# A change to a kernel

A Trainium2 kernel in raw Bass. Each change is traced through the code before it is run; then its result is given, and at the end why.

## The inputs

From the reference program:

~~~python
D_MODEL = 1024
BATCH = 1
SEQ = 1024
DEPTH = 2
GRID_W = 64
EPS = 1e-6
A_HEADS = 8
A_HEAD_DIM = D_MODEL // 16
A_WIDTH = A_HEADS * A_HEAD_DIM
CONV_WIDTH = 3
B_GROUPS = 4
B_GROUP_DIM = D_MODEL // 8
B_WIDTH = B_GROUPS * B_GROUP_DIM
EVEN_IN = 4 * A_WIDTH + 2 * B_WIDTH
EVEN_MIX = A_WIDTH + B_WIDTH
HEAD_DIM = 128
N_HEADS = D_MODEL // HEAD_DIM
N_KV_HEADS = N_HEADS // 4
Q_WIDTH = N_HEADS * HEAD_DIM
KV_WIDTH = N_KV_HEADS * HEAD_DIM
ODD_IN = 2 * Q_WIDTH + 2 * KV_WIDTH
ROPE_THETA = 10000.0
Q_BLOCK = 128
N_EVEN = (DEPTH + 1) // 2
N_ODD = DEPTH // 2
DEPTH_2 = 1
D_MIX = 2 * D_MODEL
D_POOL = D_MIX // 2
D_MLSTM = D_MIX - D_POOL
POOL_WINDOWS = (2, 4, 8, 16)
N_POOL_GROUPS = len(POOL_WINDOWS)
POOL_GROUP_DIM = D_POOL // N_POOL_GROUPS
N_HEADS_2 = 4
HEAD_DIM_2 = D_MLSTM // N_HEADS_2
QKV_BLOCK = 4
N_QKV_BLOCKS = D_MLSTM // QKV_BLOCK
CONV_WIDTH_2 = 5
CHUNK = 128
N_DIRS = 2
NEG_INF = -1e30
_drawn_inputs = setup_inputs
def setup_inputs(seed=0):
    out = dict(first_inputs(seed))
    for name, value in second_inputs(seed + 1).items():
        if name != "x":
            out[name + "_2"] = value
    return out
def setup_inputs(seed=0):
    import zlib
    import numpy as np
    out = dict(_drawn_inputs(seed))
    spreads = {}
    factors = {'norm_odd': 8.0, 'q_gain': 8.0, 'k_gain': 8.0, 'conv_b_2': 4.996}
    for name, (base, spread) in spreads.items():
        noise = np.random.default_rng([zlib.crc32(name.encode()), seed]).standard_normal(out[name].shape)
        drawn = base * np.exp(spread * noise) if base else spread * noise
        out[name] = __import__('jax').numpy.asarray(drawn.astype(out[name].dtype))
    for name, factor in factors.items():
        out[name] = (out[name] * factor).astype(out[name].dtype)
    return out
~~~

## The kernel

This version passes the check below. Parts that the changes do not touch are left out, as marked.

~~~python
from contextlib import ExitStack
import numpy as np
import concourse.bass as bass
from concourse import mybir
P = 128
S = 1024
D = 1024
KT = D // P
HALF = 512
EPS = 1e-6
F32 = mybir.dt.float32
F32R = mybir.dt.float32r
# ... lines 13 to 22 left out
PAD = 8
MH = 4
MD = 256
VE = MD + 1
CH = S // P
NDIR = 2
# ... lines 29 to 31 left out
BASE = np.cumsum([0, EVEN_IN, EVEN_OUT, ODD_IN, ODD_OUT, SEC_IN, SEC_OUT]).tolist()
# ... lines 33 to 35 left out
HI_SLOT = (0, 1, 4, 5, 6, 7, 2, 3) + tuple(range(KT, 2 * KT))
# ... lines 37 to 44 left out
def linker(eng, step):
    count = {}
    def link(instruction, semaphore=None):
        semaphore = step if semaphore is None else semaphore
        instruction.then_inc(semaphore, 1)
        count[id(semaphore)] = count.get(id(semaphore), 0) + 1
        eng.wait_ge(semaphore, count[id(semaphore)])
    def signal(semaphore):
        eng.sem_inc(semaphore, 1)
        count[id(semaphore)] = count.get(id(semaphore), 0) + 1
    return link, signal
def build(nc, x_t, weight_units, channel_params, ident_in, dft_d, dft_s, rope, edge, block_mask,
          qkv_blocks, gate_w, gate_b, pool_w, reset_mask, out):
    ctx = ExitStack()
    with ctx:
        def sem(name):
            return ctx.enter_context(nc.semaphore(name))
# ... lines 62 to 73 left out
        at = [-(-nc.sbuf_base // 32) * 32]
        def keep(name, shape, dt=F32):
            tensor = nc.alloc_sbuf_tensor_at(name, shape, dt, offset=at[0])
            size = 4
            for n in shape[1:]:
                size *= n
            at[0] += -(-size // 32) * 32
            assert at[0] <= nc.sbuf_usable_end, name
            return tensor
# ... lines 83 to 91 left out
        w_hi = keep("w_hi", [P, 2, KT * P], F32R)
        w_lo = keep("w_lo", [P, 2, KT * P], F32R)
        def col(name, i=0):
            return par[:, PARAMS[name] + i:PARAMS[name] + i + 1]
# ... lines 96 to 98 left out
        phase_start = at[0]
# ... lines 100 to 109 left out
        at[0] = phase_start
# ... lines 111 to 125 left out
        at[0] = op_start
# ... lines 127 to 135 left out
        at[0] = rest_start
# ... lines 137 to 144 left out
        assert at[0] <= rstd_start
        at[0] = rest_start
# ... lines 147 to 154 left out
        at[0] = op_start + 4 * S * (2 * KT - 4)
# ... lines 156 to 159 left out
        assert at[0] <= phase_start
        at[0] = phase_start
        u_rows = keep("u_rows", [P, KT, S + 4])
        c_rows = keep("c_rows", [P, KT, S])
# ... lines 164 to 167 left out
        y_d_start = at[0]
        y_d = keep("y_d", [P, 2, S])
        pw_sb = keep("pw_sb", [P, 2, 2, MD])
        gate_rows = keep("gate_rows", [16, S])
        at[0] = op_start
        kw_t = keep("kw_t", [P, 2, 2, S])
# ... lines 174 to 179 stand in the diff
        assert at[0] <= phase_start
        h_tok = [nc.alloc_sbuf_tensor_at(f"h_tok{h}", [P, CH, MD], F32, offset=phase_start + 8 * h * S)
                 for h in range(MH)]
        at[0] = phase_start + 4 * KT * (2 * S + 4)
# ... lines 184 to 186 left out
        g_tok = keep("g_tok", [P, CH, 32])
# ... lines 188 to 194 left out
        rows_start = at[0]
        i_row = keep("i_row", [36, S])
        f_row = keep("f_row", [36, S])
        assert at[0] <= y_d_start
        at[0] = phase_start + 4 * KT * (2 * S + 4)
        b_row = keep("b_row", [36, S])
        a_row = keep("a_row", [36, S])
        at[0] = y_d_start + 4 * 2 * S
# ... lines 203 to 205 left out
        end_row = keep("end_row", [36, CH])
        dec_tmp = keep("dec_tmp", [36, CH])
        dec_row = keep("dec_row", [36, CH])
        at[0] = rows_start
# ... lines 210 to 222 stand in the diff
        acc_f = keep("acc_f", [P, S])
        pair = [ctx.enter_context(nc.psum_tensor(f"pair{i}", [P, S], F32)) for i in range(2)]
        aux = ctx.enter_context(nc.psum_tensor("aux", [P, 4 * HALF], F32))
        consts, par_in = sem("consts"), sem("par_in")
# ... lines 227 to 230 left out
        w_split = sem("w_split")
        w_half = sem("w_half")
        w_first = sem("w_first")
        unit_done = sem("unit_done")
# ... lines 235 to 241 left out
        hi_ready, op_ready = sem("hi_ready"), sem("op_ready")
        x_stored = sem("x_stored")
        y_in = [sem(f"y_in{i}") for i in range(KT)]
        y_made = sem("y_made")
# ... lines 246 to 265 left out
        zp_scaled, mz_scaled = sem("zp_scaled"), sem("mz_scaled")
# ... lines 267 to 273 left out
        bm_loaded, bm_ready = sem("bm_loaded"), sem("bm_ready")
        prep_done, prep_act, ones_made = sem("prep_done"), sem("prep_act"), sem("ones_made")
        st_done, e_ready, wt_made = sem("st_done"), sem("e_ready"), sem("wt_made")
        a_done, b_done = sem("a_done"), sem("b_done")
        kw_ready, upd_done, state_ready, acp_ready, h_done = (
            sem("kw_ready"), sem("upd_done"), sem("state_ready"), sem("acp_ready"), sem("h_done"))
        ht_read = sem("ht_read")
        bn_ready, rh_ready, ln_done, ht_done = sem("bn_ready"), sem("rh_ready"), sem("ln_done"), sem("ht_done")
        bd_made, m_done, num_done, shift_ready, skip_ready = (
            sem("bd_made"), sem("m_done"), sem("num_done"), sem("shift_ready"), sem("skip_ready"))
# ... lines 284 to 287 left out
        def wait_job(eng, job):
            eng.wait_ge(unit_done, last_unit(job) + 1)
        OP0 = {"even": 0, "y1": KT, "odd": 2 * KT, "y2": 3 * KT, "in": 4 * KT, "y3": 5 * KT}
        UNIT0 = {"even": BASE[0], "y1": BASE[1], "odd": BASE[2], "y2": BASE[3], "in": BASE[4], "y3": BASE[5]}
        Y0 = {"y1": 0, "y2": KT, "y3": 2 * KT}
        Y_DRAM = {"y1": y1_dram, "y2": y2_dram, "y3": y3_dram}
        THROUGH = {"y1": KT - 2, "y2": KT - 1, "y3": 2 * KT - 2}
        STORED = {"y1": (0, 0), "y2": (3, 3), "y3": (7, 6)}
        def stored(layer, n):
            return 16 * (STORED[layer][n % 2] + n // 2 + 1)
        def back(layer, k):
# ... lines 299 to 304 stand in the diff
            return (pair[1][:, 0:HALF], pair[1][:, HALF:S], aux[:, 0:HALF], aux[:, HALF:S],
                    pair[0][:, 0:HALF], pair[0][:, HALF:S])[n]
        PREP = 6
        FIRST_PREP = (0, 1, 2, 4, 5, 3)
        def prep_bank(h, n):
            if h >= 1 or n in (0, 2):
                return aux[:, 0:S]
            return pair[0][:, :] if n == 5 else aux[:, S:2 * S]
# ... lines 313 to 324 stand in the diff
        @block.sync
        def _(sp):
            loaded = [0]
            def weights_to(n):
                for u in range(loaded[0], min(n, UNITS)):
                    if u >= 3:
                        sp.wait_ge(w_split, u - 2)
# ... lines 332 to 338 left out
            def store_y(layer, n, buf):
                if n < THROUGH[layer]:
                    sp.wait_ge(y_made, Y0[layer] + n + 1)
                    sp.dma_start(Y_DRAM[layer][n], buf[:, n % 2, :]).then_inc(y_stored[n % 2], 16)
            def load_y(layer, k, buf, slots):
                sp.wait_ge(y_stored[k % 2], stored(layer, k))
                if k >= slots:
                    sp.wait_ge(op_ready, OP0[layer] + k - slots + 1)
                sp.dma_start(buf[:, k % slots, :], Y_DRAM[layer][k]).then_inc(y_in[k % KT], 16)
# ... lines 348 to 370 left out
            sp.wait_ge(unit_done, BASE[2])
            sp.dma_start(rope_sb[:, :, :], rope).then_inc(rope_in, 16)
            for h in range(HEADS):
                weights_to(min(BASE[2] + 11 + 2 * h, BASE[3] + 3))
                store_y("y2", h, y_b)
                if h == HEADS - 2:
                    sp.wait_ge(unit_done, BASE[3])
# ... lines 378 to 383 left out
            sp.wait_ge(op_ready, OP0["y2"] + KT)
# ... lines 385 to 412 left out
            sp.wait_ge(y_made, Y0["y3"] + KT)
# ... lines 414 to 448 left out
            def load_mz(h):
                for t in range(2):
                    if h >= 1:
                        sp.wait_ge(y_made, Y0["y3"] + KT + 2 * h + t - 1)
                    sp.dma_start(mz_sb[:, t, :], mz_dram[2 * h + t]).then_inc(mz_in[t], 16)
            sp.wait_ge(unit_done, BASE[5])
# ... lines 455 to 459 left out
            def store_head(h):
                for t in range(2):
                    store_y("y3", KT + 2 * h + t, out_e)
# ... lines 463 to 465 left out
            for k in range(2):
                load_y("y3", k, xf, KT)
            store_head(0)
            sp.wait_ge(wt_made, NDIR * MH)
            for k in range(6, KT):
                sp.wait_ge(y_stored[k % 2], stored("y3", k))
                sp.dma_start(bm_b[:, k - 6, :], y3_dram[k]).then_inc(y_in[k], 16)
            sp.wait_ge(ht_done, 4)
            for k in range(2, 4):
                load_y("y3", k, xf, KT)
            store_head(1)
            sp.wait_ge(ht_done, 6)
# ... lines 478 to 485 stand in the diff
                if k < 6:
                    sp.wait_ge(op_ready, OP0["y3"] + KT + k + 1)
                elif k == 6:
                    sp.wait_ge(ht_done, 2 * MH)
                sp.dma_start(xf[:, k, :], x2_dram[k]).then_inc(x_loaded[k], 16)
# ... lines 491 to 493 left out
            for half in range(2):
                cols = slice(half * HALF, (half + 1) * HALF)
                for k in range(KT):
                    sp.wait_ge(out_made, KT * half + k + 1)
                    sp.dma_start(out[k][:, cols], xf[:, k, cols]).then_inc(out_stored[k % 2], 16)
# ... lines 499 to 501 left out
        def _(pool):
            def split(u):
                if u == 0:
                    pool.wait_ge(w_first, 16)
                    pool.tensor_copy(w_hi[:, 0, 0:HALF], w_raw[:, 0, 0:HALF]).then_inc(w_half, 1)
                    pool.wait_ge(w_half, 1)
                    pool.tensor_tensor(w_lo[:, 0, 0:HALF], w_raw[:, 0, 0:HALF], w_hi[:, 0, 0:HALF],
                                       ALU.subtract).then_inc(w_half, 1)
                    pool.wait_ge(w_loaded[0], 16)
                    pool.tensor_copy(w_hi[:, 0, HALF:S], w_raw[:, 0, HALF:S]).then_inc(w_hi_done, 1)
                    pool.wait_ge(w_hi_done, 1)
                    pool.tensor_tensor(w_lo[:, 0, HALF:S], w_raw[:, 0, HALF:S], w_hi[:, 0, HALF:S],
                                       ALU.subtract).then_inc(w_split, 1)
                    return
                pool.wait_ge(w_loaded[u % 3], 16 * (u // 3 + 1))
                if u >= 2:
                    pool.wait_ge(unit_done, u - 1)
                    pool.wait_ge(w_split, u - 1)
                pool.tensor_copy(w_hi[:, u % 2, :], w_raw[:, u % 3, :]).then_inc(w_hi_done, 1)
                pool.wait_ge(w_hi_done, u + 1)
                pool.tensor_tensor(w_lo[:, u % 2, :], w_raw[:, u % 3, :], w_hi[:, u % 2, :],
                                   ALU.subtract).then_inc(w_split, 1)
            def mask(h):
                pool.wait_ge(bm_loaded, 32 * (h + 1))
                for d in range(NDIR):
                    rows = bm_b[:, d, :].rearrange("p (c s) -> p c s", c=CH)
# ... lines 528 to 539 left out
        def _(pe):
            def unit(u, job, hi, lo, layer, kt0=0, wait_operand=False, first=True, last=True, slots=None):
                pe.wait_ge(w_split, u + 1)
                if first and job >= 2:
                    pe.wait_ge(pair_free[job % 2], job // 2)
                acc = pair[job % 2]
                for k in range(KT):
                    if wait_operand:
                        pe.wait_ge(op_ready, OP0[layer] + kt0 + k + 1)
                    mm = unit_tile(u, job, hi, lo, k, kt0, first, last, slots)
                mm.then_inc(unit_done, 1)
            def unit_tile(u, job, hi, lo, k, kt0=0, first=True, last=True, slots=None):
                acc = pair[job % 2]
                khi = slots[kt0 + k] if slots else kt0 + k
                wh = w_hi[:, u % 2, k * P:(k + 1) * P]
                wl = w_lo[:, u % 2, k * P:(k + 1) * P]
                for n, (w, x, kx) in enumerate(((wh, hi, khi), (wh, lo, kt0 + k), (wl, hi, khi))):
                    for half in range(2):
                        cols = slice(half * HALF, (half + 1) * HALF)
                        mm = pe.matmul(acc[:, cols], w, x[:, kx, cols],
# ... lines 560 to 577 stand in the diff
                           acc=None):
                pe.wait_ge(w_split, u + 1)
                pe.wait_ge(pair_free[u % 2], u // 2)
                for k in range(begun, KT):
                    pe.wait_ge(hi_ready, OP0[layer] + k + 1)
                    high_products(u, k, hi, slots[k], acc)
                pe.wait_ge(w_split, u + 2)
                pe.wait_ge(pair_free[(u + 1) % 2], (u + 1) // 2)
                if free is not None:
                    free()
                for k in range(KT // 2):
                    high_products(u + 1, k, hi, slots[k])
                for k in range(KT):
                    pe.wait_ge(op_ready, OP0[layer] + k + 1)
                    mm = low_products(u, k, lo, last, acc)
                mm.then_inc(unit_done, 1)
                if between is not None:
                    between()
                for k in range(KT // 2, KT):
                    high_products(u + 1, k, hi, slots[k])
                for k in range(KT):
                    mm = low_products(u + 1, k, lo, last)
                mm.then_inc(unit_done, 1)
            def norm_stats(n, acc, o):
                pe.wait_ge(acc_ready, (KT - 1) * (n + 1))
                for half in range(2):
                    cols = slice(half * HALF, (half + 1) * HALF)
                    mm = pe.matmul(o[:, cols], ones[:, :], acc[:, cols], start=True, stop=True)
                mm.then_inc(stat_done, 1)
            def half_products(u, job, half, hi, lo, kt0, first, last, between=None):
                cols = slice(half * HALF, (half + 1) * HALF)
                for k in range(KT):
                    wh = w_hi[:, u % 2, k * P:(k + 1) * P]
                    wl = w_lo[:, u % 2, k * P:(k + 1) * P]
                    slot = HI_SLOT[kt0 + k]
                    for n, (w, x) in enumerate(((wh, hi[:, slot, cols]), (wh, lo[:, kt0 + k, cols]),
# ... lines 614 to 619 left out
            def half_stats(half, acc, last, o):
# ... lines 621 to 623 left out
                pe.matmul(o[:, cols], ones[:, :], last[:, cols], start=False, stop=True).then_inc(stat_done, 1)
            def last_pair(u, job, hi, lo):
                pe.wait_ge(w_split, u + 1)
                pe.wait_ge(pair_free[job % 2], job // 2)
                half_products(u, job, 0, hi, lo, 0, True, False)
                pe.wait_ge(w_split, u + 2)
                half_products(u + 1, job, 0, hi, lo, KT, False, True).then_inc(half_done, 1)
# ... lines 631 to 634 left out
                half_products(u + 1, job, 1, hi, lo, KT, False, True).then_inc(half_done, 1)
# ... lines 636 to 639 left out
            for k in range(KT + LAG):
                if k < KT:
                    if k == KT // 2:
                        pe.wait_ge(w_split, 1)
                    pe.wait_ge(op_ready, k + 1)
                    mm = unit_tile(0, 0, op_hi, op_lo, k)
                    if k == KT - 1:
                        mm.then_inc(unit_done, 1)
                if k >= LAG:
                    if k == LAG:
                        pe.wait_ge(w_split, 2)
                    mm = unit_tile(1, 1, op_hi, op_lo, k - LAG)
            mm.then_inc(unit_done, 1)
            norm_stats(0, acc_a, aux[:, 0:S])
            def fft_channels(j):
# ... lines 655 to 659 left out
                else:
                    pe.wait_ge(y_made, 2 * j - 1)
# ... lines 662 to 696 left out
            for g in range(KV_HEADS):
                unit(BASE[2] + 2 * g, BASE[2] + 2 * g, opb_hi, opb_lo, "odd", wait_operand=(g == 0))
# ... lines 699 to 711 left out
            def piece(h, which, c, quarters):
# ... lines 713 to 715 left out
                if quarters[0] == 0:
                    pe.wait_ge(w_split, u + 1)
# ... lines 718 to 725 left out
                if quarters[-1] == 3:
                    mm.then_inc(bg_done if c == 0 else unit_done, 1)
# ... lines 728 to 801 left out
            for t in range(QT * HEADS):
# ... lines 803 to 809 left out
                if h == HEADS - 1 and i >= QT - 2:
                    if i == QT - 2:
                        pe.wait_ge(w_split, BASE[3] + 1)
                        pe.wait_ge(exp_done, QT * HEADS - 1)
                    for k in ((0, 1, 2) if i == QT - 2 else (3, 4)):
                        pe.wait_ge(hi_ready, OP0["y2"] + k + 1)
# ... lines 816 to 847 left out
            for t in range(KT):
                unit(BASE[4] + t, BASE[4] + t, op_hi, op_lo, "in", wait_operand=(t == 0))
# ... lines 850 to 854 left out
            for g in range(4):
                for i in range(4):
# ... lines 857 to 859 left out
                    if i >= 2:
# ... lines 861 to 863 left out
                        if 2 * g + m >= 1:
                            pe.wait_ge(y_made, Y0["y3"] + 2 * g + m)
# ... lines 866 to 887 left out
            def prepare(h, n):
# ... lines 889 to 896 left out
                if h >= 1 and n == 0:
                    pe.wait_ge(wt_made, NDIR * h)
                    if h >= 3:
                        pe.wait_ge(ht_read, 2 * (h - 2))
# ... lines 901 to 935 left out
            def inside(h, m):
# ... lines 937 to 945 left out
                pe.matmul(pair[0][:, d * HALF:d * HALF + VE], kw_t[:, h % 2, d, c * P:(c + 1) * P],
                          v_tok[:, h % 2, c, :], start=True, stop=True).then_inc(a_done, 1)
            inside(0, 0)
            for h in range(MH):
                for m in range(NDIR * CH):
                    n, d = m // 2, m % 2
                    c = n if d == 0 else CH - 1 - n
                    ks = NDIR * (CH - 1) * h + m
                    if n >= 1:
                        pe.wait_ge(state_ready, NDIR * ((CH - 1) * h + n - 1) + d + 1)
                        if ks > NDIR + 1:
                            pe.wait_ge(num_done, ks - NDIR - 1)
                        for i in range(2):
                            mm = pe.matmul(pair[1][:, d * HALF:d * HALF + VE],
                                           c_rows[:, 2 * h + i, c * P:(c + 1) * P], state[:, d, i, :],
# ... lines 961 to 964 left out
                    elif h + 1 < MH:
                        inside(h + 1, 0)
                    if n < CH - 1:
                        pe.wait_ge(kw_ready, ks + 1)
                        if ks >= 1:
# ... lines 970 to 976 stand in the diff
                        prepare(h + 1, m)
                    if h + 1 < MH and m == SCORES_AT:
                        head_scores(h + 1)
                    if h >= 1 and m in TURN_AT[h]:
                        if m == TURN_AT[h][0]:
                            pe.wait_ge(wt_made, NDIR * min(h + 2, MH))
                        else:
                            pe.wait_ge(ht_read, 2 * h - 1)
                        turn_head(h - 1, TURN_AT[h].index(m), aux[:, 0:S])
            def turn_last():
                pe.wait_ge(ht_read, 2 * (MH - 1))
# ... lines 988 to 993 left out
                    mm.then_inc(ht_done, 1)
            def scan_read():
                pe.wait_ge(num_done, NDIR * (CH - 1) * MH)
# ... lines 997 to 1004 stand in the diff
        def _(act):
            link, signal = linker(act, act_step)
            def norm_squares(n, x, sq, acc, x0):
                for k in range(KT):
                    act.wait_ge(x_done, x0 + k + 1)
                    square(n, k, x, sq, acc)
            def square(n, k, x, sq, acc):
                if k >= 3:
                    act.wait_ge(acc_ready, (KT - 1) * n + k - 2)
                link(act.activation(acc[:, :] if k == 0 else sq[:, k % 2, :], x[:, k, :], ACT.Square),
                     sq_ready)
            def gained(k, x, gain, hi):
                link(act.activation(hi[:, k, :], x[:, k, :], ACT.Copy, scale=col(gain, k)), hi_ready)
            def norm_ahead(bias=eps_col):
                link(act.activation(ln_ahead[:, :], bias[:, :], ACT.Ln, bias=bias[:, :]))
            def norm_rstd(count, sums, rstd, bias=eps_col):
                act.wait_ge(stat_done, count)
# ... lines 1022 to 1028 stand in the diff
                if k < THROUGH[layer]:
                    act.wait_ge(y_in[k % KT], back(layer, k))
                else:
                    act.wait_ge(y_made, Y0[layer] + k + 1)
                link(act.activation(hi[:, k if slot is None else slot, :], src, ACT.Copy), hi_ready)
# ... lines 1034 to 1040 left out
            for j in range(AB):
# ... lines 1042 to 1045 left out
                link(act.activation(bu[:, :, :].rearrange("p a b -> p (a b)"), pair[u % 2][:, :],
                                     ACT.Copy), bu_ready)
                signal(pair_free[u % 2])
                wait_job(act, u + 1)
                if j >= 1:
                    act.wait_ge(y_made, 2 * j)
                link(act.activation(ax_sb[:, :], pair[(u + 1) % 2][:, :], ACT.Copy), ax_ready)
# ... lines 1053 to 1060 left out
                link(act.activation(full[:, 0:HALF_SET], sets[:, 0:HALF_SET], ACT.Copy))
                for k1 in range(HALF_SET, RADIX):
                    link(act.activation(full[:, k1, :, 1:P], sets[:, RADIX - k1, :, P - 1:0:-1], ACT.Copy))
                link(act.activation(full[:, HALF_SET:RADIX, :, 0], sets[:, RADIX - HALF_SET:0:-1, :, 0], ACT.Copy),
# ... lines 1065 to 1074 left out
            act.wait_ge(op_ready, OP0["y1"] + KT)
# ... lines 1076 to 1081 left out
            act.wait_ge(op_ready, OP0["odd"] + KT)
# ... lines 1083 to 1203 left out
            def log_sigmoid():
# ... lines 1205 to 1207 left out
                link(act.activation(t_row[:, :], t_row[:, :], ACT.Exp, scale=-1.0))
                link(act.activation(t_row[:, :], t_row[:, :], ACT.Ln, bias=ones[0:36, 0:1]), row_act)
            def gate_factors():
                d0, d1 = slice(0, MH), slice(32, 32 + MH)
                act.wait_ge(row_dve, 1)
                link(act.activation(b_row[d0, :], t_row[d0, :], ACT.Exp, scale=-1.0))
                link(act.activation(b_row[d1, :], reversed_row(t_row[d1, :]), ACT.Exp, scale=-1.0))
# ... lines 1215 to 1222 left out
            def take(h, n):
                act.wait_ge(prep_done, PREP * h + (FIRST_PREP.index(n) if h == 0 else n) + 1)
                if h >= 2 and n == 0:
                    act.wait_ge(a_done, NDIR * CH * (h - 1))
                    act.wait_ge(upd_done, NDIR * (CH - 1) * (h - 1))
                src = prep_bank(h, n)
# ... lines 1229 to 1232 left out
                elif n < 4:
                    act.wait_ge(ones_made, 1)
                    dst = v_tok[:, b, chunks, 0:MD]
                    src = src.rearrange("p (c d) -> p c d", c=4)
                else:
                    dst = k_tok[:, b, chunks, :].rearrange("p c d -> p (c d)")
                link(act.activation(dst, src, ACT.Copy), prep_act)
            def weigh_keys(h, m):
# ... lines 1241 to 1250 stand in the diff
                if q == 0:
                    act.wait_ge(gt_ready, 1)
                if c == 0:
                    act.wait_ge(bm_ready, NDIR * h + d + 1)
                r = MH * d + h
                cols = slice(c * P, (c + 1) * P)
                link(act.activation(bm_b[:, d, cols], bm_b[:, d, cols], ACT.Exp,
                                     bias=g_tok[:, c, r:r + 1]), e_ready)
            def head_factor(h):
                act.wait_ge(bn_ready, h + 1)
                link(act.activation(rstd_h[:, :], bn2[:, h % 2, :, 1], ACT.Ln, bias=eps_col[:, :]))
                link(act.activation(rstd_h[:, :], rstd_h[:, :], ACT.Exp, scale=-0.5), rh_ready)
# ... lines 1263 to 1272 left out
            def norm_step(h, c):
                if c == 0:
                    act.wait_ge(shift_ready, h + 1)
                link(act.activation(h_tok[h][:, c, :], h_tok[h][:, c, :], ACT.Identity,
                                     bias=shift_h[:, c:c + 1], scale=rstd_h[:, c:c + 1]))
                if c == CH - 1:
# ... lines 1279 to 1287 stand in the diff
                n, d = m // 2, m % 2
                g = NDIR * CH * h + m
                act.wait_ge(a_done, g + 1)
                if g >= 4:
                    act.wait_ge(h_done, g - 3)
# ... lines 1293 to 1306 stand in the diff
                        head_factor(h - 1)
                    if h >= 1 and m in LN_AT[h]:
                        for c in LN_AT[h][m]:
                            norm_step(h - 1, c)
                    if h >= 1 and m in SKIP_AT[h]:
                        out_skip(h - 1, SKIP_AT[h].index(m))
                    if h == LAST and m in EARLY_HI:
# ... lines 1314 to 1326 left out
            act.wait_ge(upd_done, NDIR * (CH - 1) * MH)
            for k in range(KT, 2 * KT):
                y3_hi(k)
            for k in range(KT - 1):
                act.wait_ge(x_done, 2 * KT + k + 1)
                square(3, k, xf, sq_f, acc_f)
            act.wait_ge(acc_ready, (KT - 1) * 3 + KT - 3)
            for half in range(2):
                cols = slice(half * HALF, (half + 1) * HALF)
                act.wait_ge(x_done, 3 * KT + half)
                link(act.activation(sq_f[:, (KT - 1) % 2, cols], xf[:, KT - 1, cols], ACT.Square), sq_ready)
# ... lines 1338 to 1343 left out
        def _(dve):
# ... lines 1345 to 1347 left out
            def gained_low(k, x, gain, op0, hi, lo):
                dve.wait_ge(hi_ready, op0 + k + 1)
                link(dve.scalar_tensor_tensor(out=lo[:, k, :], in0=x[:, k, :], scalar=gain,
                                              in1=hi[:, k, :], op0=ALU.mult, op1=ALU.subtract), op_ready)
            def low(k, full, op0, hi=None, lo=None):
                dve.wait_ge(hi_ready, op0 + k + 1)
# ... lines 1354 to 1447 left out
            def add_residual(unit0, k, x):
                job = unit0 + k
                wait_job(dve, job)
                src = aux[:, 0:S] if job == BASE[3] else pair[job % 2][:, :]
# ... lines 1452 to 1495 left out
            def q_token_half(h, c):
# ... lines 1497 to 1499 left out
                else:
                    dve.wait_ge(unit_done, u + 1)
# ... lines 1502 to 1506 left out
            def z_token_half(h, c):
# ... lines 1508 to 1510 left out
                else:
                    dve.wait_ge(unit_done, u + 1)
# ... lines 1513 to 1612 left out
            for t in range(KT):
# ... lines 1614 to 1620 left out
                acc = conv_acc[:, t % 2, 0:S]
# ... lines 1622 to 1629 left out
            for g, w in enumerate(WINDOWS):
                left = (w - 1) // 2
                right = w - 1 - left
                for i in range(2):
                    n = 2 * g + i
                    token_scaled(BASE[4] + 8 + 4 * g + i, pool_pad[:, PAD:PAD + S])
                    src, length, span, b = pool_pad[:, :], S + 2 * PAD, 1, 0
                    while span < w:
# ... lines 1638 to 1640 left out
                        src, b, span = conv_acc[:, b, :], 1 - b, 2 * span
# ... lines 1642 to 1651 left out
                for i in range(2):
# ... lines 1653 to 1656 left out
                    if n >= 2:
                        dve.wait_ge(y_stored[n % 2], stored("y3", n - 2))
# ... lines 1659 to 1666 left out
            def mixer_gate(t):
                if t < 2:
                    dve.wait_ge(y_stored[t], stored("y3", KT - 2 + t))
# ... lines 1670 to 1734 left out
            def add_parts(h, m):
                n, d = m // 2, m % 2
                g = NDIR * CH * h + m
                ks = NDIR * (CH - 1) * h + m
                c = n if d == 0 else CH - 1 - n
                r = MH * d + h
                if n < CH - 1:
                    dve.wait_ge(upd_done, ks + 1)
# ... lines 1743 to 1751 left out
                if n >= 1:
                    dve.wait_ge(b_done, ks - 1)
                    link(dve.scalar_tensor_tensor(out=num, in0=pair[1][:, d * HALF:d * HALF + VE],
                                                scalar=g_tok[:, c, 8 + r:9 + r], in1=num,
                                                op0=ALU.mult, op1=ALU.add), num_done)
            def denominators(h, n):
                den = num_a[:, n % 2, :, MD]
# ... lines 1759 to 1762 left out
            def statistics(h, c, last):
                link(dve.bn_stats(bn6[:, c, :], h_tok[h][:, c, :]))
                link(dve.bn_aggr(bn2[:, h % 2, c, :], bn6[:, c, :]))
                if last:
                    signal(bn_ready)
            def divide(h, n, d):
                c = n if d == 0 else CH - 1 - n
                num = num_a[:, n % 2, d, 0:MD]
# ... lines 1771 to 1773 left out
                else:
                    link(dve.scalar_tensor_tensor(out=h_tok[h][:, c, :], in0=num,
                                           scalar=small[:, 1, d:d + 1], in1=h_tok[h][:, c, :],
                                           op0=ALU.mult, op1=ALU.add), h_done)
                    if h >= LAST - 1:
                        statistics(h, c, n == CH - 1 and d == 1)
            def norm_shift(h):
                dve.wait_ge(rh_ready, h + 1)
                link(dve.scalar_tensor_tensor(out=shift_h[:, :], in0=bn2[:, h % 2, :, 0], scalar=-1.0, in1=rstd_h[:, :],
                                              op0=ALU.mult, op1=ALU.mult), shift_ready)
            def out_gain(h, i, src):
# ... lines 1785 to 1806 stand in the diff
                for n in range(CH):
                    add_parts(h, NDIR * n)
                    if n >= 1:
                        divide(h, n - 1, 1)
                    elif h >= 1:
                        divide(h - 1, CH - 1, 1)
# ... lines 1813 to 1820 stand in the diff
                    denominators(h, n)
                    divide(h, n, 0)
# ... lines 1823 to 1850 stand in the diff
                dve.wait_ge(x_loaded[k], 48)
                link(dve.scalar_tensor_tensor(out=xf[:, k, :], in0=xf[:, k, :], scalar=col("final_norm", k),
                                       in1=rstd_f[:, :], op0=ALU.mult, op1=ALU.mult))
            residual(0)
            residual(1)
            for k in range(KT):
                if k >= 1:
                    accumulate(3, k - 1, sq_f, acc_f)
                if k < KT - 1:
                    add_residual(BASE[5], k, xf)
                if k + 2 < KT:
                    residual(k + 2)
            def last_sum(half):
                cols = slice(half * HALF, (half + 1) * HALF)
                dve.wait_ge(half_done, half + 1)
                link(dve.tensor_tensor(xf[:, KT - 1, cols], pair[(BASE[5] + KT - 1) % 2][:, cols],
                                       xf[:, KT - 1, cols], ALU.add), x_done)
            def final(half, k):
                cols = slice(half * HALF, (half + 1) * HALF)
                link(dve.scalar_tensor_tensor(out=xf[:, k, cols], in0=xf[:, k, cols], scalar=col("norm_out", k),
# ... lines 1871 to 1881 left out
def _tables():
# ... lines 1883 to 1885 left out
    scale = 1.0 / np.sqrt(S * P)
# ... lines 1887 to 1917 left out
        cols, k0 = b if isinstance(b, tuple) else (b, 0)
# ... lines 1919 to 1975 left out
~~~

## The check

Each version is built for the chip and then run in the instruction-level simulator with its race detector on. The run must end, and the outputs must be finite and agree with the reference within bounds. A version can fail by a data race, a semaphore race, a deadlock, NaN or inf, wrong values, a read of memory that it has not written, or a refusal by the build. The simulator fills memory that was never written with NaN and refuses most reads of bytes that still belong to an earlier tile. The race detector takes semaphore waits and drains, with what follows from them, as order. Queue order serves between TensorE's matmuls and transposes, except in the row-tile case below; on another engine it does not order a compute instruction's write after an earlier compute instruction's read, whatever the distance. It also counts as data races, when nothing orders them, two engines on one PSUM bank and 32-partition quadrant, reads included; two matmuls from different row tiles of one tiling mode into one bank and quadrant; and two Pool instructions in which different Q7 cores both read or both write the same 16 partitions, the cores being counted from each operand's start partition. A wait on an engine's compute instruction covers its earlier compute instructions. Most reads of SBUF or PSUM bytes last written under another tensor's name are refused, padding included.

## Change 1, to the kernel above

~~~diff
--- before.py
+++ after.py
@@ -174,6 +174,7 @@
         k_tok = keep("k_tok", [P, 2, CH, MD])
         state = keep("state", [P, NDIR, 2, VE])
         num_a = keep("num_a", [P, 2, NDIR, VE])
+        k_w = keep("k_w", [P, 2, NDIR, MD])
         assert at[0] <= op_start + 4 * S * (2 * KT - 2)
         at[0] = op_start + 4 * S * (2 * KT - 2)
         mz_sb = keep("mz_sb", [P, 2, S])
@@ -210,13 +211,15 @@
         g_rows = keep("g_rows", [32, S])
         at[0] = rows_start
         v_tok = keep("v_tok", [P, 2, CH, VE])
-        k_w = keep("k_w", [P, NDIR, MD])
+        at[0] += 4 * NDIR * MD
+        assert at[0] >= max(phase_start + 4 * S * 3 * KT, y_d_start + 4 * 2 * S)
         bm_b = keep("bm_b", [P, NDIR, S])
         out_e = keep("out_e", [P, 2, S])
         at[0] = op_start
         o_hi = keep("o_hi", [P, 2 * KT, S], F32R)
         assert at[0] == phase_start
         xf = keep("xf", [P, KT, S])
+        out_last = nc.alloc_sbuf_tensor_at("out_last", [P, 2, S], F32, offset=at[0] + 4 * S * (2 * KT - 2))
         o_lo = keep("o_lo", [P, 2 * KT, S], F32R)
         rstd_f = keep("rstd_f", [P, S])
         sq_f = keep("sq_f", [P, 2, S])
@@ -299,6 +302,8 @@
             before = {"y1": 0, "y2": int(k < THROUGH["y1"]),
                       "y3": int(k % KT < THROUGH["y1"]) + int(k % KT < THROUGH["y2"])}[layer]
             return 16 * (before + k // KT + 1)
+        def out_buffer(h):
+            return out_e if h < LAST else out_last
         def side_bank(h, n):
             if h >= 1:
                 return pair[1][:, 0:HALF]
@@ -313,12 +318,13 @@
         SCORES_AT = 8
         DECAY_AT = {1: (0, 3), 2: (3, 6), 3: (6, 9), 4: (9, 12), 5: (12, 15), 6: (15, 16)}
         LAST = MH - 1
-        FACTOR_AT = [8] * LAST + [2]
-        LN_AT = [{9: (0, 1, 2, 3), 10: (4, 5, 6, 7)}] * LAST + [{4: (0, 1, 2), 5: (3, 4, 5), 6: (6, 7)}]
-        SKIP_AT = [(11, 12)] * LAST + [(6, 7)]
-        TURN_AT = [(12, 14)] * LAST + [(7, 9)]
-        SHIFT_AT = [9] * LAST + [3]
-        GAIN_AT = [(13, 15)] * LAST + [(8, 10)]
+        STATS_AT = {0: (0, 1), 1: (2,), 2: (3,), 3: (4, 5), 4: (6, 7)}
+        FACTOR_AT = [7] * LAST + [2]
+        LN_AT = [{8: (0, 1, 2), 9: (3, 4, 5), 10: (6, 7)}] * LAST + [{4: (0, 1, 2), 5: (3, 4, 5), 6: (6, 7)}]
+        SKIP_AT = [(10, 11)] * LAST + [(6, 7)]
+        TURN_AT = [(11, 13)] * LAST + [(7, 9)]
+        SHIFT_AT = [8] * LAST + [3]
+        GAIN_AT = [(12, 14)] * LAST + [(8, 10)]
         EARLY_HI = {0: 0, 1: 1, 8: 2, 9: 3, 13: 4, 14: 5}
         ROWS_AT = 2
         block = ctx.enter_context(nc.Block())
@@ -478,8 +484,10 @@
             for k in range(4, 6):
                 load_y("y3", k, xf, KT)
             weights_to(BASE[5] + 4)
+            for k in range(KT, KT + 4):
+                load_y("y3", k, xf, KT)
             store_head(2)
-            for k in range(KT, THROUGH["y3"]):
+            for k in range(KT + 4, THROUGH["y3"]):
                 load_y("y3", k, xf, KT)
             weights_to(BASE[5] + 5)
             for k in range(KT):
@@ -560,18 +568,18 @@
                                        start=(first and k == 0 and n == 0),
                                        stop=(last and k == KT - 1 and n == 2))
                 return mm
-            def high_products(u, k, hi, slot, acc=None):
+            def high_products(u, k, hi, slot, acc=None, first=True):
                 acc = pair[u % 2] if acc is None else acc
                 for w in (w_hi, w_lo):
                     for half in range(2):
                         cols = slice(half * HALF, (half + 1) * HALF)
                         pe.matmul(acc[:, cols], w[:, u % 2, k * P:(k + 1) * P], hi[:, slot, cols],
-                                  start=(k == 0 and w is w_hi), stop=False)
-            def low_products(u, k, lo, last, acc=None):
+                                  start=(first and k == 0 and w is w_hi), stop=False)
+            def low_products(u, k, lo, last, acc=None, kt0=0):
                 acc = pair[u % 2] if acc is None else acc
                 for half in range(2):
                     cols = slice(half * HALF, (half + 1) * HALF)
-                    mm = pe.matmul(acc[:, cols], w_hi[:, u % 2, k * P:(k + 1) * P], lo[:, k, cols],
+                    mm = pe.matmul(acc[:, cols], w_hi[:, u % 2, k * P:(k + 1) * P], lo[:, kt0 + k, cols],
                                    start=False, stop=(last and k == KT - 1))
                 return mm
             def first_pair(u, layer, hi, lo, slots=tuple(range(KT)), last=True, free=None, between=None, begun=0,
@@ -970,7 +978,7 @@
                             pe.wait_ge(state_ready, ks)
                         for i in range(2):
                             o = aux[:, 2 * HALF + i * HALF:2 * HALF + i * HALF + VE]
-                            mm = pe.matmul(o, k_w[:, d, i * P:(i + 1) * P], v_tok[:, h % 2, c, :],
+                            mm = pe.matmul(o, k_w[:, ks // 2 % 2, d, i * P:(i + 1) * P], v_tok[:, h % 2, c, :],
                                            start=True, stop=True)
                         mm.then_inc(upd_done, 1)
                     if h + 1 < MH and m < PREP:
@@ -997,8 +1005,17 @@
             pe.wait_ge(acp_ready, NDIR * CH * MH)
             first_pair(BASE[5], "y3", o_hi, o_lo, HI_SLOT, last=False, free=scan_read, between=turn_last)
             for n, (e, i) in enumerate(Y3_UNITS):
-                if 2 <= n < 2 * KT - 2:
-                    unit(BASE[5] + n, BASE[5] + e, o_hi, o_lo, "y3", kt0=KT * i, wait_operand=(n == 2),
+                if n == 2:
+                    pe.wait_ge(w_split, BASE[5] + n + 1)
+                    for k in range(KT):
+                        pe.wait_ge(hi_ready, OP0["y3"] + KT + k + 1)
+                        high_products(BASE[5] + n, k, o_hi, HI_SLOT[KT + k], pair[BASE[5] % 2], first=False)
+                    for k in range(KT):
+                        pe.wait_ge(op_ready, OP0["y3"] + KT + k + 1)
+                        mm = low_products(BASE[5] + n, k, o_lo, True, pair[BASE[5] % 2], kt0=KT)
+                    mm.then_inc(unit_done, 1)
+                elif 3 <= n < 2 * KT - 2:
+                    unit(BASE[5] + n, BASE[5] + e, o_hi, o_lo, "y3", kt0=KT * i,
                          first=(i == 0), last=(i == 1), slots=HI_SLOT)
             last_pair(BASE[5] + 2 * KT - 2, BASE[5] + KT - 1, o_hi, o_lo)
         @block.scalar
@@ -1022,7 +1039,7 @@
                 link(act.activation(rstd[:, :], sums, ACT.Ln, bias=bias[:, :], scale=1.0 / D))
                 link(act.activation(rstd[:, :], rstd[:, :], ACT.Exp, scale=-0.5), rstd_ready)
             def y3_hi(k):
-                src = xf[:, k % KT, :] if k < 6 or KT <= k < THROUGH["y3"] else (bm_b if k < KT else out_e)[:, k % 2, :]
+                src = xf[:, k % KT, :] if k < 6 or KT <= k < THROUGH["y3"] else (bm_b if k < KT else out_last)[:, k % 2, :]
                 y_hi("y3", k, src, o_hi, HI_SLOT[k])
             def y_hi(layer, k, src, hi, slot=None):
                 act.wait_ge(unit_done, UNIT0[layer])
@@ -1241,10 +1258,10 @@
                 n, d = m // 2, m % 2
                 ks = NDIR * (CH - 1) * h + m
                 c = n if d == 0 else CH - 1 - n
-                if ks >= 2:
-                    act.wait_ge(upd_done, ks - 1)
+                if ks >= 4:
+                    act.wait_ge(upd_done, ks - 3)
                 r = 16 + MH * d + h
-                link(act.activation(k_w[:, d, :], k_tok[:, h % 2, c, :], ACT.Copy, scale=g_tok[:, c, r:r + 1]),
+                link(act.activation(k_w[:, ks // 2 % 2, d, :], k_tok[:, h % 2, c, :], ACT.Copy, scale=g_tok[:, c, r:r + 1]),
                      kw_ready)
             def decayed(h, q):
                 d, c = q // CH, q % CH
@@ -1279,9 +1296,13 @@
                     signal(ln_done)
             def out_skip(h, i):
                 n = 2 * h + i
-                if h >= 1:
+                if 1 <= h < LAST:
                     act.wait_ge(y_stored[i], stored("y3", KT + 2 * h - 2 + i))
-                link(act.activation(out_e[:, i, :], c_rows[:, n, :], ACT.Copy, scale=col("skip", n)), skip_ready)
+                if h == LAST:
+                    act.wait_ge(a_done, NDIR * CH * MH)
+                    act.wait_ge(upd_done, NDIR * (CH - 1) * MH)
+                link(act.activation(out_buffer(h)[:, i, :], c_rows[:, n, :], ACT.Copy, scale=col("skip", n)),
+                     skip_ready)
             for n in FIRST_PREP:
                 take(0, n)
             def inside_copy(h, m):
@@ -1293,14 +1314,16 @@
                 link(act.activation(num_a[:, n % 2, d, :], pair[0][:, d * HALF:d * HALF + VE],
                                      ACT.Copy), acp_ready)
             weigh_keys(0, 0)
+            weigh_keys(0, 1)
             inside_copy(0, 0)
             for h in range(MH):
                 for m in range(NDIR * CH):
                     nh, nm = (h, m + 1) if m + 1 < NDIR * CH else (h + 1, 0)
                     if nh < MH:
-                        if nm < NDIR * (CH - 1):
-                            weigh_keys(nh, nm)
                         inside_copy(nh, nm)
+                    kh, km = (h, m + 2) if m + 2 < NDIR * CH else (h + 1, m + 2 - NDIR * CH)
+                    if kh < MH and km < NDIR * (CH - 1):
+                        weigh_keys(kh, km)
                     if h + 1 < MH and m < PREP:
                         take(h + 1, m)
                     if h >= 1 and m == FACTOR_AT[h]:
@@ -1785,22 +1808,25 @@
                 n = 2 * h + i
                 dve.wait_ge(ht_done, n + 1)
                 dve.wait_ge(skip_ready, n + 1)
-                link(dve.scalar_tensor_tensor(out=out_e[:, i, :], in0=src, scalar=col("mh_norm", n),
-                                            in1=out_e[:, i, :], op0=ALU.mult, op1=ALU.add), ht_read)
+                out_i = out_buffer(h)[:, i, :]
+                link(dve.scalar_tensor_tensor(out=out_i, in0=src, scalar=col("mh_norm", n),
+                                            in1=out_i, op0=ALU.mult, op1=ALU.add), ht_read)
             def out_gate(h, i):
                 dve.wait_ge(mz_in[i], 16 * (h + 1))
-                link(dve.tensor_tensor(out_e[:, i, :], out_e[:, i, :], mz_sb[:, i, :], ALU.mult), y_made)
+                out_i = out_buffer(h)[:, i, :]
+                link(dve.tensor_tensor(out_i, out_i, mz_sb[:, i, :], ALU.mult), y_made)
             for d in range(NDIR):
                 weigh_scores(0, d)
             def y_low(k):
-                src = xf[:, k % KT, :] if k < 6 or KT <= k < THROUGH["y3"] else (bm_b if k < KT else out_e)[:, k % 2, :]
+                src = xf[:, k % KT, :] if k < 6 or KT <= k < THROUGH["y3"] else (bm_b if k < KT else out_last)[:, k % 2, :]
                 dve.wait_ge(hi_ready, OP0["y3"] + k + 1)
                 low_part(o_lo[:, k, :], src, o_hi[:, HI_SLOT[k], :], op_ready)
             def side_work(h, m):
                 if h >= 1 and m in GAIN_AT[h]:
                     out_gain(h - 1, GAIN_AT[h].index(m), aux[:, 0:S])
-                if 1 <= h < LAST and m < CH:
-                    statistics(h - 1, m, m == CH - 1)
+                if 1 <= h < LAST:
+                    for c in STATS_AT.get(m, ()):
+                        statistics(h - 1, c, c == CH - 1)
                 if h >= 1 and m == SHIFT_AT[h]:
                     norm_shift(h - 1)
             for h in range(MH):
@@ -1813,8 +1839,6 @@
                     side_work(h, NDIR * n)
                     if n == 1 and h >= 2:
                         out_gate(h - 2, 1)
-                    if n == 6 and h == LAST:
-                        out_gate(h - 1, 1)
                     if n == 5 and h < LAST:
                         weigh_scores(h + 1, 1)
                     add_parts(h, NDIR * n + 1)
@@ -1823,28 +1847,29 @@
                     if n == 0 and h >= 2:
                         out_gate(h - 2, 0)
                     side_work(h, NDIR * n + 1)
-                    if n in (2, 3) and h == LAST:
-                        y_low(n - 2)
                     if n == 4 and h < LAST:
                         weigh_scores(h + 1, 0)
-                    if n == 5 and h == LAST:
-                        out_gate(h - 1, 0)
             divide(MH - 1, CH - 1, 1)
-            for k in range(2, 4):
+            for k in range(4):
                 y_low(k)
-            norm_shift(MH - 1)
+            norm_shift(LAST)
             for k in range(4, 6):
                 y_low(k)
             dve.wait_ge(skip_ready, 2 * MH)
-            for k in range(6, 11):
+            for k in range(6, 8):
                 y_low(k)
+            for i in range(2):
+                out_gate(LAST - 1, i)
+            for k in range(8, 10):
+                y_low(k)
+            for i in range(2):
+                out_gain(LAST, i, aux[:, i * S:(i + 1) * S])
             dve.wait_ge(ln_done, MH)
-            y_low(11)
+            for k in range(10, 12):
+                y_low(k)
             for i in range(2):
-                out_gain(MH - 1, i, aux[:, i * S:(i + 1) * S])
-                y_low(12 + i)
-                out_gate(MH - 1, i)
-            for k in (14, 15):
+                out_gate(LAST, i)
+            for k in range(12, 16):
                 y_low(k)
             dve.wait_ge(r_loaded, 16)
             def residual(k):
~~~

### Trace

1. Diff in order.
 - k_w becomes [P,2,NDIR,MD] and moves after num_a in the operand region. Its old 2048 bytes stay as a gap, with a new assert.
 - out_last (2×S) is placed over o_lo slots 14 and 15. `out_buffer` picks out_e or out_last.
 - STATS_AT is new. FACTOR, LN, SKIP, TURN, SHIFT and GAIN move one step earlier for heads before LAST.
 - SP loads y3 tiles 8..11 before `store_head(2)`.
 - high_products and low_products gain first/kt0. PE reads k_w with `ks // 2 % 2`. Unit n==2 is written out.
 - ACT: weigh_keys waits `ks - 3` and runs two steps ahead; out_skip has new waits.
 - DVE: the statistics, y_low, out_gate and out_gain order changes.

2. Space for k_w. From op_start: kw_t 16384, k_tok 16384, state 4112 padded to 4128, num_a 4128, k_w 4096. The sum is 45120, limit 57344. k_w holds bytes 41024..45120, which are o_hi slots 10 and 11. EARLY_HI reaches only slots 0,1,4,5,6,7. Slots 8 and up are written after `act.wait_ge(upd_done, NDIR * (CH - 1) * MH)` = 56, the last k_w read. The earlier operands there precede prep_done, which ACT waits for in take.

3. Do slots 8..10 also hit state and num_a while in use? y3_hi(8) waits for y_in of load 8. That load waits `op_ready` OP0+1, which is y_low(0), now after `divide(MH - 1, CH - 1, 1)`. The last num_a read, and the state reads behind num_done, come first.

4. k_w rotation. ks=0 and 1 use slot 0, ks=2 and 3 slot 1, ks=4 slot 0 again with wait upd_done ≥ 1, exactly the update of ks=0. Middle: ks=14 (head 1, m=0) has 7%2=1, last used by ks=10; the wait is upd_done ≥ 11, which is update 10. Last: ks=55 waits 52, covering ks=51. PE uses the same ks and waits kw_ready ks+1.

5. Is every key block made once, in order? Before the loop 0 and 1; at m=0 km=2; m=11 gives 13; m=12 and 13 give 14 and 15, skipped; m=14 and 15 give the next head's 0 and 1. k_tok of that head was filled at m<6 by ACT itself. Head 3's k_tok (slots 6 and 7) is last read at m=11, before EARLY_HI writes at 13 and 14, and each ACT link waits. No cycle: update m needs the ACT trip m-2, which waits only for update m-4.

6. Statistics. In n=0, `divide(h - 1, CH - 1, 1)` finishes chunk 0 before side_work(h,0), so chunks 0 and 1 may be read. STATS_AT covers 0..7 once, signalling bn_ready at m=4; head_factor waits for it at m=7. Heads 2 and 3 take statistics inside divide and use bn2 by parity, so head 1's are not overwritten early.

7. Could SHIFT at 8 deadlock with LN at 8? ACT trip 7 first does inside_copy(8), then head_factor. DVE add_parts(h,8) needs that copy, then norm_shift needs rh_ready. ACT trip 8 does inside_copy(9), which needs h_done 16h+6 (already given), then norm_step. It moves.

8. TURN at 11. PE waits wt_made 2(h+2). DVE issues weigh_scores(h+1,0) after side_work(9) and (h+1,1) in n=5 before add_parts(h,11). These need PE trips up to 10 and the scores of m=8, all earlier. ln_done comes from ACT trip 10, skip_ready from trips 10 and 11, gain at 12. The second turn at 13 waits ht_read 2h-1 from DVE m=12, which needs PE trips only up to 12. Gain at 14 follows. aux[:,0:S] is guarded by wt_made before and ht_read between turns; prepare(3,0) waits ht_read 2.

9. out_last address. xf ends at phase_start+32768; adding 57344 gives 90112..98304, exactly o_lo[14] and o_lo[15]. The new assert puts bm_b at or above 98304, so v_tok and the old k_w gap may lie below. Whether the assert holds depends on sizes in left-out lines. The old order (y_low(10) ending 77824 before ln_done, y_low(11) after it) suits rows_start a little above 79808.

10. Who still reads v_tok when out_last is written? out_skip(LAST) waits a_done 64 and upd_done 56, all v_tok matmuls. DVE writes out_last after skip_ready. All names are written before read: out_skip writes, out_gain and out_gate read and write, y3_hi reads.

11. y_low(14) reads out_last[:,0] and writes o_lo[:,14] over the same bytes. It is an exact element alias, read under the name that last wrote it. ACT's read is ordered by hi_ready OP0+15. PE reads o_lo after op_ready. low_part's body is left out; its operands are out, source and hi, so an in-place subtraction keeps values.

12. Other y_low targets: slots 0..5 end at 57344, while c_rows 6 starts at 57472. Slots 6 and up come after skip_ready 8. c_rows 4 and 5 were read by out_skip(2), covered by out_gain(2). Slots 10 and 11, near shift_h and rstd_h, now follow ln_done.

13. SP order at the tail. Loads 8..11 need y_low(0..3) and stores of heads 0 and 1 only: stored for 8 is 192, for 10 is 208. y_low(0..3) need early hi tiles 0..3, so nothing waits for store_head(2). out_gate(LAST-1) follows y_low(7); then head 2 is stored, and loads 12 and 13 follow. load_mz(3) waits y_made 29, which is out_gate(2,0). The exact place of that call is left out.

14. DVE tail. y_low(0..7) feed the first unit; then turn_last gives ht_done 7 and 8. In between y_low(8) and (9) need loads 8 and 9. Slots 14 and 15 of o_hi overlay mz_sb; the same y_made waits free them. No cycle appears.

15. out_e and sq_f/acc_f share bytes. Head 2's store reads out_e; loads 12 and 13 wait y_stored, and ACT waits their y_in before any square. Dropping the out_e wait for LAST is harmless since LAST writes elsewhere.

16. Unit n==2: w_split BASE[5]+3 covers both weight halves. Accumulator pair[BASE[5]%2] needs Y3_UNITS[2] to be job 0, operand half 1. The table is left out, but wait_operand at n==2 and two open first units agree. `first=False` keeps start off, kt0=KT picks o_lo 8..15, hi slots are HI_SLOT[8+k], and the last product stops. The three products match the old unit. Later i=1 units follow op_ready OP0+16 on the same queue.

17. Weighing: every printed access is ordered. The riskiest is out_last over v_tok and o_lo, closed by `act.wait_ge(a_done, NDIR * CH * MH)` with the upd_done wait, and by hi_ready before the in-place write. What remains open is the unseen layout sizes and the Y3_UNITS table. The forecast is a pass.

Verdict before the run: it passes the check (chance of passing: 86 in 100).

### Result

The version passed the check. It also gave the right result on a Trainium2 chip.

## Why change 1 passed

A near version failed with a data race:

~~~text
RaceCondition: Single-core race (core 0)
WRITE(y_d_112) without proper synchronization with prior op WRITE(bm_b_148) which is Pool instruction #192, but this WRITE is only synchronized with Pool instructions through #191.
Prior Instruction I-1242 :  PL TensorScalarAffineSelect out=[dt.float32@bm_b_148_set:[[2048, 128], [1, 1024]]] in=[R[Pool_val_-246811958_1243], dt.float32@bm_b_148_set:[[2048, 128], [1, 1024]]] base=0 pattern=[[0, 8], [1, 128]] channel_multiplier=-1 compare_op=AluOpType.is_ge fill_value=nan  update:S[bm_ready]++1
[cut]
~~~

From that version to this one:

~~~diff
--- before.py
+++ after.py
@@ -212,5 +212,6 @@
         at[0] = rows_start
         v_tok = keep("v_tok", [P, 2, CH, VE])
-        at[0] = phase_start + 4 * S * (3 * KT)
+        at[0] += 4 * NDIR * MD
+        assert at[0] >= max(phase_start + 4 * S * 3 * KT, y_d_start + 4 * 2 * S)
         bm_b = keep("bm_b", [P, NDIR, S])
         out_e = keep("out_e", [P, 2, S])
~~~

The easiest break is the placement of `bm_b`. Moving `k_w` out frees 4·2·256 = 2048 bytes after `v_tok`. `at[0] += 4 * NDIR * MD` keeps exactly those bytes, so `bm_b` and `out_e` keep the addresses of the passing kernel. The new assert keeps `bm_b` above both the end of `o_lo` (`phase_start` + 98304) and the end of `y_d` (`y_d_start` + 8192).

The near version set `bm_b` at `phase_start + 4 * S * (3 * KT)`, which looks only at `o_lo`. Its message pairs Pool #192, the affine select on `bm_b_148` that raises `bm_ready`, with a write to `y_d_112` synchronized only through #191. So the two tensors share bytes, and nothing orders mask and write. The message does not name the instruction that writes `y_d`, and its lines are left out. That the overlap sits at the top of `y_d` is likely, since `y_d_start` is not printed. The rule is the checker's: two writes to the same bytes, TensorE's matmuls and transposes among themselves apart (but not in the row-tile case), need an order from semaphore waits or drains.

The double-buffered `k_w` holds by `act.wait_ge(upd_done, ks - 3)`. `out_last` over `v_tok` holds by the `a_done` wait for 64 and the `upd_done` wait for 56.

The trace in hindsight. The forecast was right, with one real risk only half closed. Two statements are too wide, though neither changes the forecast. Step 1 says that LN moves one step earlier, but `LN_AT` only starts at 8 instead of 9 and still ends at 10. Step 5 says that ACT trip m-2 "waits only for update m-4", but that trip also runs `inside_copy`, which waits on `a_done` and `h_done`. Steps 4, 5 and 10 decided the rotation and the reuse of `v_tok`; their counts (`ks` = 14 waits 11, `ks` = 55 waits 52, 64 and 56) hold. Step 1 noted that the old 2048 bytes "stay as a gap", but no step concluded that `bm_b` therefore does not move, and none traced `y_d` against `bm_b`. Step 9 used the assert only for `out_last` and left it open; the build settles it. Step 15's shared bytes of `out_e` and `sq_f`/`acc_f` rested on an unprinted address. The pass also settles step 16's reliance on the left-out `Y3_UNITS` table, step 11's on `low_part` and step 13's on the unseen `load_mz` call.

To carry over. When a tensor leaves the middle of a hand-placed SBUF layout, compute whether the tensors after it move, and check their new bytes against every older tensor still written or read at that time, not only against the one the new address was chosen for.
